# A change to a kernel

A Trainium2 kernel in Tile. Each change is traced through the code before it is run; then its result is given, and at the end why.

## The inputs

From the reference program:

~~~python
D_MODEL = 2048
BATCH = 1
SEQ = 256
DEPTH = 2
N_MEM = 256
N_MIXERS = 2
N_DIFF_LAYERS = (DEPTH + 1) // 2
N_MLA_LAYERS = DEPTH // 2
ROPE_THETA = 500000.0
Q_BLOCK = 128
EPS = 1e-6
DA_HEAD_DIM = 128
DA_HEADS = D_MODEL // (2 * DA_HEAD_DIM)
DA_ROT = DA_HEAD_DIM // 4
MLA_NOPE = 128
MLA_ROPE = 64
MLA_V = 128
MLA_HEADS = D_MODEL // MLA_V
MLA_Q_LORA = D_MODEL // 4
MLA_KV_LORA = D_MODEL // 4
CA_HEADS = 4
CA_HEAD_DIM = 128
D_FF = 4 * D_MODEL
kernel_name = "hybrid_diffattn_mla_memxattn_sqrelu"
_drawn_inputs = setup_inputs
def setup_inputs(seed: int = 0) -> dict:
    key = jax.random.key(seed)
    ks = jax.random.split(key, 22)
    D = D_MODEL
    return {
        "x": _normal(ks[0], (BATCH, SEQ, D), 1.0),
        "mem": _normal(ks[1], (BATCH, N_MEM, D), 1.0),
        "positions": jnp.broadcast_to(jnp.arange(SEQ, dtype=jnp.int32), (BATCH, SEQ)),
        "attn_norm": _gain(ks[2], (DEPTH, D)),
        "cross_norm": _gain(ks[3], (DEPTH, D)),
        "mlp_norm": _gain(ks[4], (DEPTH, D)),
        "mem_norm": _gain(ks[5], (D,)),
        "final_norm": _gain(ks[6], (D,)),
        "da_wqkv": _normal(ks[7], (N_DIFF_LAYERS, D, 3 * D), D ** -0.5),
        "da_lambda": _normal(ks[8], (N_DIFF_LAYERS, 4, DA_HEAD_DIM), 0.1),
        "da_subln": _gain(ks[9], (N_DIFF_LAYERS, 2 * DA_HEAD_DIM)),
        "da_wo": _normal(ks[10], (N_DIFF_LAYERS, D, D), D ** -0.5),
        "mla_wdown": _normal(ks[11], (N_MLA_LAYERS, D, MLA_Q_LORA + MLA_KV_LORA + MLA_ROPE), D ** -0.5),
        "mla_q_norm": _gain(ks[12], (N_MLA_LAYERS, MLA_Q_LORA)),
        "mla_kv_norm": _gain(ks[13], (N_MLA_LAYERS, MLA_KV_LORA)),
        "mla_wuq": _normal(ks[14], (N_MLA_LAYERS, MLA_Q_LORA, MLA_HEADS * (MLA_NOPE + MLA_ROPE)), MLA_Q_LORA ** -0.5),
        "mla_wukv": _normal(ks[15], (N_MLA_LAYERS, MLA_KV_LORA, MLA_HEADS * (MLA_NOPE + MLA_V)), MLA_KV_LORA ** -0.5),
        "mla_wo": _normal(ks[16], (N_MLA_LAYERS, MLA_HEADS * MLA_V, D), (MLA_HEADS * MLA_V) ** -0.5),
        "ca_wq": _normal(ks[17], (DEPTH, D, CA_HEADS * CA_HEAD_DIM), D ** -0.5),
        "ca_wkv": _normal(ks[18], (DEPTH, D, 2 * CA_HEADS * CA_HEAD_DIM), D ** -0.5),
        "ca_wo": _normal(ks[19], (DEPTH, CA_HEADS * CA_HEAD_DIM, D), (CA_HEADS * CA_HEAD_DIM) ** -0.5),
        "mlp_wup": _normal(ks[20], (DEPTH, D, D_FF), D ** -0.5),
        "mlp_wdown": _normal(ks[21], (DEPTH, D_FF, D), D_FF ** -0.5),
    }
def setup_inputs(seed=0):
    import zlib
    import numpy as np
    out = dict(_drawn_inputs(seed))
    spreads = {}
    factors = {'cross_norm': 8.0,
     'mlp_norm': 2.703,
     'mem_norm': 8.0,
     'final_norm': 2.789,
     'da_subln': 3.83,
     'mla_q_norm': 8.0,
     'mla_kv_norm': 8.0}
    for name, (base, spread) in spreads.items():
        noise = np.random.default_rng([zlib.crc32(name.encode()), seed]).standard_normal(out[name].shape)
        drawn = base * np.exp(spread * noise) if base else spread * noise
        out[name] = __import__('jax').numpy.asarray(drawn.astype(out[name].dtype))
    for name, factor in factors.items():
        out[name] = (out[name] * factor).astype(out[name].dtype)
    return out
~~~

## The kernel

This version passes the check below. Parts that the changes do not touch are left out, as marked.

~~~python
import math
from contextlib import ExitStack
import numpy as np
import concourse.bass as bass
import concourse.tile as tile
from concourse import mybir
from concourse._compat import with_exitstack
F32 = mybir.dt.float32
F32R = mybir.dt.float32r
I32 = mybir.dt.int32
AF = mybir.ActivationFunctionType
ALU = mybir.AluOpType
AX = mybir.AxisListType
P = 128
D = 2048
S = 256
NT = 2
# ... lines 18 to 25 stand in the diff
SC_DA = 1.0 / math.sqrt(128)
SC_MLA = 1.0 / math.sqrt(192)
SC_CA = 1.0 / math.sqrt(128)
DA_ROT, MLA_ROPE = 32, 64
NF = DA_ROT // 2 + MLA_ROPE // 2
G_ATTN, G_CROSS, G_MLP, G_MEM, G_Q, G_KV, G_SUB, NG = 0, 32, 64, 96, 112, 116, 120, 122
C_ID, C_MASK, C_FREQ, NC_ = 0, 128, 256, 256 + NF
@with_exitstack
def trunk(ctx, tc, x, xT, mem, memT, positions, gcols, gfinal, lam_vecs, consts, W, out):
    nc = tc.nc
    def pool(name, bufs, space=None):
        kw = {"space": space} if space else {}
        return ctx.enter_context(tc.tile_pool(name=name, bufs=bufs, **kw))
# ... lines 39 to 49 stand in the diff
        return f"{s}_{serial[0]}"
    def unit():
        return units.tile([P, 2, 4, S], F32R, tag="unit", name=nm("unit"))
# ... lines 53 to 60 stand in the diff
    class Task:
        def __init__(self, gen):
            self.gen = gen
            self.done = False
            self.waits = None
            self.ready = clock[0]
            self.serial = serial[0]
            side.append(self)
            self.step()
        def step(self):
            try:
                d = next(self.gen)
            except StopIteration:
                self.done = True
                side.remove(self)
                return
            if isinstance(d, Task):
                self.waits = d
            else:
                self.waits = None
                self.ready = clock[0] + d
        def due(self):
            if self.waits is not None:
                if not self.waits.done:
                    return math.inf
                self.waits = None
                self.ready = clock[0]
            return self.ready
    def pump():
        while True:
            now = [t for t in side if t.due() <= clock[0]]
            if not now:
                return
            min(now, key=lambda t: (t.ready, t.serial)).step()
    def need(tasks):
        for task in tasks:
            while not task.done:
                nxt = min(side, key=lambda t: (t.due(), t.serial))
                clock[0] = max(clock[0], nxt.due())
                nxt.step()
    class Held:
        def __init__(self, tile):
            self.tile = tile
            self.tasks = []
# ... lines 105 to 110 stand in the diff
        while not free_banks[0]:
            yield 0.5
        free_banks[0] -= 1
        return bank()
    def give_back():
        free_banks[0] += 1
    def mmul(o, stationary, moving, start, stop):
        n = 1
        for d in moving.shape[1:]:
            n *= d
        clock[0] += max(0.11, n / 2400 + 0.0133)
        return nc.tensor.matmul(o, stationary, moving, start=start, stop=stop)
    def flip(o, src):
        clock[0] += 0.109
        nc.tensor.transpose(o, src, ident)
    def f32(ap):
        return ap.bitcast(F32)
    def load(dst, src, queue=None):
        tc.keep_in_program_order((queue or nc.sync).dma_start(dst, src))
    stream = []
    def raw_tile():
        return wraw.tile([P, 4 * CH], F32, tag="raw", name=nm("raw"))
    def split_weights(src, width, pieces=2, loads=1, queue=None):
        raw = raw_tile()
        n = 4 * width
# ... lines 136 to 141 stand in the diff
            at = i * m % (n // 2)
            if at == 0:
                halves.append([whalf.tile([P, 2 * CH], F32R, tag=tag, name=nm(tag)) for tag in ("whi", "wlo")])
            hi, lo = (w[:, at : at + m] for w in halves[-1])
            r = raw[:, i * m : (i + 1) * m]
            nc.scalar.copy(hi, r)
            nc.vector.tensor_tensor(lo, r, f32(hi), ALU.subtract)
# ... lines 149 to 159 stand in the diff
        fill()
        got = ready.pop(0)
        fill()
        taken[0] += 1
# ... lines 164 to 187 stand in the diff
            for h, (hi, lo) in enumerate(take()):
                ready_unit(u)
                for t in range(NT):
                    part(u, h, hi, lo, t)
        if turns:
            parts = [(u, h, *w) for u in (n - 2, n - 1) for h, w in enumerate(take())]
            for u in (n - 2, n - 1):
                ready_unit(u)
            for t in range(NT):
                for p in parts:
                    part(*p, t)
        return ps
    def mm3(o, sh, sl, mh, ml, start, stop):
# ... lines 201 to 213 stand in the diff
    def split(dst, t, src):
        n = src.shape[1]
        hi = dst[:, 0, :n, t * P : (t + 1) * P]
# ... lines 217 to 223 stand in the diff
        for k in range(4):
            flip(pt[:, k * P : (k + 1) * P], src[:, k * P : (k + 1) * P])
        return pt.rearrange("p (k t) -> p k t", k=4)
    def given_unit(src, u, gcol):
        dst = Held(unit())
        rows = raw_tile().rearrange("p (k t) -> p k t", t=S)
        for k in (0, 2):
            load(rows[:, k : k + 2], src[:, 4 * u + k : 4 * u + k + 2, :])
            for i in (k, k + 1):
                raw, hi, gain = rows[:, i], dst[:, 0, i], g[:, gcol + 4 * u + i : gcol + 4 * u + i + 1]
# ... lines 234 to 236 left out
    def sum_squares(acc, src):
        junk = work.tile([P, CH], mybir.dt.bfloat16, tag="junk", name=nm("junk"), bufs=1)
        nc.scalar.activation(junk[:, : src.shape[1]], src, AF.Square, accum_out=acc)
    def rsqrt_mean(ss, n, count, extra=None):
# ... lines 241 to 244 left out
    def row_norm(ss, count):
        tot = small.tile([P, 1], F32, tag="tot", name=nm("tot"))
        nc.vector.tensor_reduce(tot, ss, AX.X, ALU.add)
        return rsqrt_mean(tot, 1, count)
    def times(r, c, keep_name):
        o = small.tile([P, 1], F32, tag="times", name=nm(keep_name))
        nc.vector.tensor_scalar(o, r, c, None, ALU.mult)
        return o
    class Stream:
# ... lines 254 to 260 stand in the diff
            xc = xs[t][:, c * CH : (c + 1) * CH]
            def task():
                sum_squares(self.ss[t][:, c : c + 1], xc)
                yield T_ADD
                pt = transpose4(xc, ps)
                split(self.units[c], t, scaled(pt, g[:, self.gcol + 4 * c : self.gcol + 4 * c + 4]))
                yield T_TURN
            self.units[c].run(task())
# ... lines 269 to 279 stand in the diff
        a, b = view[:, :, 0:half], view[:, :, half : 2 * half]
        c = cos.unsqueeze(1).broadcast_to([P, heads, half])
        s = sin.unsqueeze(1).broadcast_to([P, heads, half])
        m = [work.tile([P, heads, half], F32, tag=f"rope{i}", name=nm("rope"), padded_shape=[P, 4, 32], bufs=1) for i in range(2)]
        n = [work.tile([P, heads, half], F32, tag=f"rope{i + 2}", name=nm("rope"), padded_shape=[P, 4, 32], bufs=1) for i in range(2)]
        e = nc.gpsimd
        e.tensor_tensor(m[0], a, c, ALU.mult)
        e.tensor_tensor(m[1], b, s, ALU.mult)
        e.tensor_tensor(n[0], b, c, ALU.mult)
        e.tensor_tensor(n[1], a, s, ALU.mult)
        e.tensor_tensor(a, m[0], m[1], ALU.subtract)
        e.tensor_tensor(b, n[0], n[1], ALU.add)
    def heads_T(ps, t, scale, dst, rot=None, spare=False, given=None):
        def task():
            while given and not given():
                yield 0.5
            e = evacuate(ps, scale() if given else scale)
            if rot:
                cos, sin, heads, half = rot
                rope(e.rearrange("p (h d) -> p h d", h=heads), cos, sin, heads, half)
            yield T_ROT if rot else T_EV
            b = ps
            if spare:
                b = yield from side_bank()
            split(dst, t, transpose4(e, b))
            if spare:
                give_back()
            yield T_TURN
        dst.run(task())
    def values(ps, t, scale, dst):
        hi = dst[:, 0, 2 * t : 2 * t + 2, :].rearrange("p a b -> p (a b)")
        lo = dst[:, 1, 2 * t : 2 * t + 2, :].rearrange("p a b -> p (a b)")
        nc.scalar.activation(hi, ps, AF.Copy, scale=scale)
        nc.vector.scalar_tensor_tensor(lo, ps, scale, f32(hi), ALU.mult, ALU.subtract)
    def val(v, half, kb, lo, n):
        return v[:, half, 2 * kb : 2 * kb + 2, :].rearrange("p a b -> p (a b)")[:, lo : lo + n]
    def softmax(sb, n):
# ... lines 317 to 323 stand in the diff
                pr[:, i * w : (i + 1) * w], sb[:, i * w : (i + 1) * w], AF.Exp,
                bias=nmax[:, i : i + 1], accum_out=ssum[:, i : i + 1],
            )
        rs = small.tile([P, 4], F32, tag="rsum", name=nm("rsum"))
        nc.vector.reciprocal(rs[:, :n], ssum[:, :n])
        return pr, rs
# ... lines 330 to 336 stand in the diff
    def scores(sb, blocks, nk, t, causal):
        m = len(blocks)
        view = sb[:, : m * nk].rearrange("p (m k) -> p m k", m=m)
        masked = causal and nk == P
        if masked:
            mmul(view, identr, maskr.unsqueeze(1).broadcast_to([P, m, P]), True, False)
        for b, pairs in enumerate(blocks):
            n = len(pairs)
            for i, (q, qi, mh, ml) in enumerate(pairs):
                qs = slice(t * P, (t + 1) * P)
                end = b == m - 1 if masked else not causal
                mm3(view[:, b], q[:, 0, qi, qs], q[:, 1, qi, qs], mh, ml, i == 0 and not masked, i == n - 1 and end)
# ... lines 349 to 355 stand in the diff
            pr, rs = softmax(sb, len(heads))
            nc.vector.tensor_tensor(
                pr.rearrange("p (h k) -> p h k", k=nk), pr.rearrange("p (h k) -> p h k", k=nk),
                rs[:, : len(heads)].unsqueeze(2).broadcast_to([P, len(heads), nk]), ALU.mult,
            )
            yield T_SM
            pt = transpose4(pr, sb)
            nb = nk // P
            for p in range(heads[0] // 2, heads[-1] // 2 + 1):
                at = (2 * p - heads[0]) * nb
                src = pt[:, at : at + 2 * nb].rearrange("p (h b) q -> p h b q", b=nb)
                hi = pTs[p][:, 0, :, :nb, t * P : (t + 1) * P]
# ... lines 368 to 380 left out
        def result(p, po):
            hi = dst[:, 0, 2 * p : 2 * p + 2, :]
            src = po.rearrange("p (h q) -> p h q", h=2)
# ... lines 384 to 386 left out
        def task():
            for i in inputs:
                yield i
            blocks = []
            if causal:
                blocks.append(Task(probs(0, range(4), P)))
                yield 2.7
            for p in range(2):
                for t in range(1 if causal else 0, NT):
                    blocks.append(Task(probs(t, range(2 * p, 2 * p + 2), S)))
                    yield 1.3
            for b in blocks:
                yield b
            if causal:
                for p in range(2):
                    po = yield from side_bank()
                    for i in range(2):
                        for kb in range(2):
                            weighted(po, p, i, kb, PASSES, kb == 0, kb == 1)
                    result(p, po)
                    give_back()
                    yield 1.3
            else:
                pos_ = []
                for p in range(2):
                    pos_.append((yield from side_bank()))
                while not v():
                    yield 0.5
                for kb, passes in ((0, PASSES), (1, PASSES[:2]), (1, PASSES[2:])):
                    for p in range(2):
                        for i in range(2):
                            weighted(pos_[p], p, i, kb, passes, kb == 0 and i == 0, passes == PASSES[2:] and i == 1)
                for p in range(2):
                    result(p, pos_[p])
                    give_back()
            yield T_TURN
        dst.run(task())
    def attend_diff(q, k, v, dst, coef, subcols):
        def block(t, heads, out):
# ... lines 426 to 430 left out
            pr, rs = softmax(sb, n)
            nc.vector.tensor_tensor(rs[:, :n], rs[:, :n], coef[:, :n], ALU.mult)
            a = work.tile([P, S], F32, tag="a", name=nm("a"))
            for i in range(len(heads)):
                p0 = pr[:, 2 * i * nk : (2 * i + 1) * nk]
                p1 = pr[:, (2 * i + 1) * nk : (2 * i + 2) * nk]
# ... lines 437 to 440 left out
            pT = prob_T(a, 2, sb)
# ... lines 442 to 447 left out
            for i, h in enumerate(heads):
                for kb in range(nb):
                    blk = slice((i * nb + kb) * P, (i * nb + kb + 1) * P)
                    mm3(
                        po[:, h * S : (h + 1) * S], pT[:, 0, blk], pT[:, 1, blk],
                        val(v, 0, kb, h * S, S), val(v, 1, kb, h * S, S), kb == 0, kb == nb - 1,
                    )
        def normed(t, blocks, out):
            for b in blocks:
                yield b
            po = out[0]
            ss = small.tile([P, 2], F32, tag="ss2", name=nm("ss2"))
# ... lines 460 to 466 stand in the diff
            )
            yield T_NORM
            split(dst, t, scaled(transpose4(os, po), subcols))
            give_back()
            yield T_TURN
        def task():
            for i in q.tasks + k.tasks:
                yield i
            out = [[], []]
            b0 = Task(block(0, (0, 1), out[0]))
            yield 4.0
            b1 = Task(block(1, (0,), out[1]))
            n0 = Task(normed(0, [b0], out[0]))
            yield 4.0
            b2 = Task(block(1, (1,), out[1]))
            yield Task(normed(1, [b1, b2], out[1]))
            yield n0
        dst.run(task())
    def plan_k(name, n, width=CH, start=0):
        plan.extend((name, start + i, width) for i in range(n))
    def plan_rows(name, g):
        plan.extend((name, 4 * c + g, CH) for c in range(4))
    plan_k("da_wqkv", 24)
    for gi in range(1, 4):
        plan_rows("da_wo", gi - 1)
        if gi < 3:
            plan_k("da_wqkv", 12, start=12 * (gi + 1))
    plan_k("ca_wkv0", 4)
    plan_rows("da_wo", 3)
    def plan_cross(l):
        plan_k(f"ca_wq{l}", 4)
# ... lines 498 to 506 stand in the diff
    plan_k("mla_wdown_end", 4, 320)
    def plan_mla(gi):
        plan.append(("mla_uq_rope", gi, 256))
        plan.append(("mla_uq", gi, CH))
        plan.append(("mla_ukv", 2 * gi, CH))
        plan.append(("mla_ukv", 2 * gi + 1, CH))
# ... lines 513 to 530 left out
    for _ in range(WARM):
        nc.tensor.matmul(idle, blank[:, :P], blank, start=True, stop=True)
    acts = []
# ... lines 534 to 542 left out
    ang, turn = (
        work.tile([P, 4, 32], F32, tag=f"rope{i}", name=n, bufs=1)
# ... lines 545 to 551 left out
    def x_pieces(at, n):
        for t, c in [(t, c) for t in range(NT) for c in range(4)][at : at + n]:
            xc = xs[t][:, c * CH : (c + 1) * CH]
# ... lines 555 to 560 left out
        norm.rstd = [row_norm(norm.ss[t], D)[:, 0:1] for t in range(NT)]
# ... lines 562 to 564 left out
    def tables():
# ... lines 566 to 577 left out
        nc.vector.scalar_tensor_tensor(ang, ang, math.pi / 2.0, turn, ALU.add, ALU.add)
        nc.vector.tensor_scalar(ang, ang, PI_LE, -PI_LE, ALU.min, ALU.max)
        nc.scalar.activation(cos, ang, AF.Sin)
        lv = lamv.rearrange("p (a b) d -> p a b d", b=2)
        nc.vector.tensor_tensor(lp, lv[:, :, 0, :], lv[:, :, 1, :], ALU.mult)
        nc.vector.tensor_reduce(ls, lp, AX.X, ALU.add)
        nc.scalar.activation(ls, ls, AF.Exp)
        nc.vector.memset(coef, 1.0)
        nc.vector.tensor_tensor(coef[:, 1:2], ls[:, 1:2], ls[:, 0:1], ALU.subtract)
        nc.vector.tensor_scalar(coef[:, 1:2], coef[:, 1:2], -LAMBDA_INIT, None, ALU.add)
# ... lines 588 to 601 stand in the diff
            k = keep.tile([P, 1], F32, name=nm("memr"))
            nc.vector.tensor_copy(k, r[:, 0:1])
            mem_rstd.append(k)
    def keep2(rs, scale, tag):
        o = []
        for t in range(NT):
            k = small.tile([P, 1], F32, tag=tag, name=nm(tag), bufs=4)
            nc.vector.tensor_scalar(k, rs[t], scale, None, ALU.mult)
            o.append(k)
        return o
    def mem_keys(m):
        mk = Held(unit())
        ps = matmul_chunk(m)
# ... lines 615 to 617 left out
    def mem_values(m):
        mv = unit()
        ps = matmul_chunk(m, turns=True)
        for t in range(NT):
# ... lines 622 to 628 stand in the diff
                add_residual(t, c, ps[t])
                nxt.feed(c, t, ps[t])
        return nxt
    def project_group(o, nxt=None, each=None):
        for c in range(4):
# ... lines 634 to 636 left out
            for t in range(NT):
                add_residual(t, c, ps[t])
                if nxt:
                    nxt.feed(c, t, ps[t])
    def attention(project, attend, mid, gcol):
        held = project(0)
        last = None
        m = []
        for gi in range(4):
# ... lines 646 to 652 left out
            last = o
        mk = mem_keys(m)
        nxt = Stream(gcol)
        project_group(last, nxt)
        return nxt, m, mk
    def cross(l, norm, m, mk):
# ... lines 659 to 661 left out
        ps = matmul_chunk(a)
        for t in range(NT):
            heads_T(ps[t], t, rq[t], q)
        o = Held(unit())
        mv = []
        attend4(
            lambda h, nk: [(q, h, mk[:, 0, h, :], mk[:, 1, h, :])], q.tasks + mk.tasks,
            lambda: mv[0] if mv else None, o, False,
        )
        mv.append(mem_values(m))
        return project_out([o], G_MLP + 16 * l)
    def mlp(l, norm, gnext):
# ... lines 674 to 709 stand in the diff
    hooks[2] = lambda: x_pieces(0, 1)
    hooks[3] = lambda: x_pieces(1, 1)
    hooks[4] = lambda: x_pieces(2, 2)
# ... lines 713 to 715 left out
    def project_diff(gi):
        q, k, v = Held(unit()), Held(unit()), unit()
        for i, dst in enumerate((q, k)):
            ps = matmul_chunk(acts)
# ... lines 720 to 724 left out
        ps = matmul_chunk(acts)
# ... lines 726 to 733 left out
    )
    norm = cross(0, norm, m, mk)
    norm = mlp(0, norm, G_ATTN + 16)
    acts = norm.done()
    rk = keep2(norm.rstd, 1.0, "r1")
    hm = MLA_ROPE // 2
    krope = Held(half_unit())
    LAT = 3 * P
    def latent_piece(es, at, ps, lo, n):
        for t in range(NT):
            nc.scalar.activation(es[t][:, at : at + n], ps[t][:, lo : lo + n], AF.Copy, scale=rk[t])
    def latent(es, gcol):
        dst = Held(unit())
        rs = []
        def task(t):
            yield T_EV
            b = yield from side_bank()
            split(dst, t, scaled(transpose4(es[t], b), g[:, gcol : gcol + 4]))
            give_back()
            yield T_TURN
        for t in range(NT):
            ss = small.tile([P, 1], F32, tag="ssl", name=nm("ssl"))
            sum_squares(ss, es[t])
# ... lines 757 to 765 stand in the diff
    latent_piece(eq, LAT, ps, 0, CH - LAT)
    latent_piece(ekv, 0, ps, CH - LAT, 2 * LAT - CH)
    cq, rs = latent(eq, G_Q)
    rq = keep2(rs, SC_MLA, "rq")
    ps = matmul_chunk(acts, 320)
# ... lines 771 to 777 stand in the diff
    ckv, rs = latent(ekv, G_KV)
    rkv = keep2(rs, 1.0, "rkv")
    def shared_key():
# ... lines 781 to 785 left out
        b = yield from side_bank()
        for t in range(NT):
            pt = b[:, 2 * t * P : 2 * (t + 1) * P]
# ... lines 789 to 794 left out
    def project_latent(gi):
        qr, q, k, v = Held(half_unit()), Held(unit()), Held(unit()), unit()
        ps = matmul_chunk([cq], 256)
        def rotated(ps):
# ... lines 799 to 805 left out
            for t in range(NT):
                pt = b[:, 2 * t * P : 2 * (t + 1) * P]
# ... lines 808 to 814 left out
        ps = matmul_chunk([cq])
# ... lines 816 to 819 left out
        ps = matmul_chunk([ckv])
        for t in range(NT):
            heads_T(ps[t], t, rkv[t], k, spare=True)
        ps = matmul_chunk([ckv])
# ... lines 824 to 826 left out
    def attend_latent(held, o):
        qr, q, k, v = held
        attend4(
            lambda h, nk: [
                (q, h, k[:, 0, h, :nk], k[:, 1, h, :nk]),
                (qr, h // 2, krope[:, 0, h % 2, :nk], krope[:, 1, h % 2, :nk]),
            ],
            qr.tasks + q.tasks + k.tasks + krope.tasks, v, o, True,
        )
    norm, m, mk = attention(project_latent, attend_latent, lambda gi: None, G_CROSS + 16)
    norm = cross(1, norm, m, mk)
# ... lines 838 to 844 stand in the diff
        if c < 3:
            nc.gpsimd.tensor_tensor(xs[t][:, cc], xs[t][:, cc], gf[:, cc], ALU.mult)
            return
        r = row_norm(ss[t], D)
        for i in (3, 0, 1, 2):
            cc = slice(i * CH, (i + 1) * CH)
            y = xs[t][:, cc]
            if i == 3:
                nc.vector.scalar_tensor_tensor(y, y, r[:, 0:1], gf[:, cc], ALU.mult, ALU.mult)
            elif i == 2:
                nc.vector.tensor_scalar(y, y, r[:, 0:1], None, ALU.mult)
# ... lines 856 to 862 stand in the diff
    K, N = w.shape
    a = w.reshape(K // CH, 4, P, N // width, width)
    a = a.transpose(3, 0, 2, 1, 4)
    return np.ascontiguousarray(a).reshape(-1, P, 4 * width)
def _pack_down(w):
    return np.concatenate([_pack(b) for b in np.split(w, MLP_BLOCKS)])
def _layout(i):
    f = {k: np.asarray(v) for k, v in i.items()}
# ... lines 871 to 890 left out
    cols = np.concatenate([np.arange(m * D + gi * CH, m * D + (gi + 1) * CH) for gi in range(4) for m in range(3)])
# ... lines 892 to 928 left out
~~~

## The check

Each version is built for the chip and then run in the instruction-level simulator with its race detector on. The run must end, and the outputs must be finite and agree with the reference within bounds. A version can fail by a data race, a semaphore race, a deadlock, NaN or inf, wrong values, a read of memory that it has not written, or a refusal by the build. The simulator fills memory that was never written with NaN and refuses most reads of bytes that still belong to an earlier tile. Tile gives a tile its slot at its first write; tiles of one tag take their slots in the order in which the code first writes them, while other ready work may be reordered; a deadlock over slots is found when the kernel is built.

## Change 1, to the kernel above

~~~diff
--- before.py
+++ after.py
@@ -18,8 +18,9 @@
 CH = 512
 EPS = 1e-6
 WARM = 16
-RAWS = 4
-MLP_BLOCKS = 4
+RAWS = 6
+MLP_BLOCKS = 8
+SEVEN = (1, 3, 5, 7)
 T_EV, T_TURN, T_ROT, T_SM, T_SQ, T_ADD, T_NORM = 2.6, 2.6, 9.0, 6.5, 4.4, 2.2, 4.5
 NEG = -1.0e30
 LAMBDA_INIT = 0.8 - 0.6 * math.exp(-0.3 * 0)
@@ -39,11 +40,10 @@
     keep = pool("keep", 1)
     wraw = pool("wraw", RAWS)
     whalf = pool("whalf", 4)
-    units = pool("units", 10)
+    units = pool("units", 11)
     work = pool("work", 2)
-    small = pool("small", 6)
-    ps_mm = pool("ps_mm", 4, bass.MemoryType.PSUM)
-    ps_ax = pool("ps_ax", 4, bass.MemoryType.PSUM)
+    small = pool("small", 3)
+    banks = pool("banks", 8, bass.MemoryType.PSUM)
     serial = [0]
     def nm(s):
         serial[0] += 1
@@ -53,8 +53,7 @@
     def half_unit():
         return units.tile([P, 2, 2, S], F32R, tag="half", name=nm("half"), bufs=3)
     def bank(tag="ax"):
-        p = ps_mm if tag == "mm" else ps_ax
-        return p.tile([P, CH], F32, tag=tag, name=nm(tag))
+        return banks.tile([P, CH], F32, tag="bank", name=nm(tag))
     clock = [0.0]
     side = []
     free_banks = [4]
@@ -105,6 +104,8 @@
         def run(self, gen):
             self.tasks.append(Task(gen))
             return self
+        def get(self, half, kk, t):
+            return self.tile[:, half, kk, t * P : (t + 1) * P]
         def __getitem__(self, i):
             return self.tile[i]
     def side_bank():
@@ -136,6 +137,8 @@
         m = n // loads
         for i in range(loads):
             load(raw[:, i * m : (i + 1) * m], src[:, i * m : (i + 1) * m], queue)
+        return halves_of(raw, n, pieces)
+    def halves_of(raw, n=4 * CH, pieces=2):
         m = n // pieces
         halves = []
         for i in range(pieces):
@@ -149,11 +152,15 @@
         return halves
     plan = []
     ready = []
-    AHEAD = 3
+    AHEAD = 4
     def fill():
         while len(ready) < AHEAD and plan:
-            name, i, width = plan.pop(0)
-            ready.append(split_weights(W[name][i, :, : 4 * width], width))
+            job = plan.pop(0)
+            if callable(job):
+                ready.append(job())
+            else:
+                name, i, width = job
+                ready.append(split_weights(W[name][i, :, : 4 * width], width))
     taken = [0]
     hooks = {}
     def take():
@@ -164,24 +171,22 @@
         if taken[0] in hooks:
             hooks[taken[0]]()
         return got
+    def unit_part(o, a, h, hi, lo, t, first, last):
+        width = o.shape[-1]
+        for k in range(2):
+            kk = 2 * h + k
+            ah, al = a.get(0, kk, t), a.get(1, kk, t)
+            wh = hi[:, k * width : (k + 1) * width]
+            wl = lo[:, k * width : (k + 1) * width]
+            mmul(o, ah, wh, first and kk == 0, False)
+            mmul(o, ah, wl, False, False)
+            mmul(o, al, wh, False, last and kk == 3)
+        pump()
     def matmul_chunk(acts, width=CH, turns=False):
         ps = [bank("mm") for _ in range(NT)]
         n = len(acts)
         def part(u, h, hi, lo, t):
-            o = ps[t][:, :width]
-            a = acts[u]
-            for k in range(2):
-                kk = 2 * h + k
-                first = u == 0 and kk == 0
-                last = u == n - 1 and kk == 3
-                ah = a[:, 0, kk, t * P : (t + 1) * P]
-                al = a[:, 1, kk, t * P : (t + 1) * P]
-                wh = hi[:, k * width : (k + 1) * width]
-                wl = lo[:, k * width : (k + 1) * width]
-                mmul(o, ah, wh, first, False)
-                mmul(o, ah, wl, False, False)
-                mmul(o, al, wh, False, last)
-            pump()
+            unit_part(ps[t][:, :width], acts[u], h, hi, lo, t, u == 0, u == n - 1)
         def ready_unit(u):
             need(acts[u].tasks)
         for u in range(n - 2 if turns else n):
@@ -201,13 +206,13 @@
         mmul(o, sh, mh, start, False)
         mmul(o, sh, ml, False, False)
         mmul(o, sl, mh, False, stop)
-    const = keep.tile([P, NC_], F32, name="const")
+    const = work.tile([P, NC_], F32, tag="ev", name="const", padded_shape=[P, CH], bufs=4)
     g = keep.tile([P, NG], F32, name="g")
     pos = keep.tile([P, NT], I32, name="pos")
-    lamv = work.tile([P, 4, P], F32, tag="ev", name="lamv", bufs=6)
+    lamv = work.tile([P, 4, P], F32, tag="ev", name="lamv", bufs=4)
     xs = [keep.tile([P, D], F32, name=f"x{t}") for t in range(NT)]
-    ident = const[:, C_ID : C_ID + P]
     identr = keep.tile([P, P], F32R, name="identr")
+    ident = f32(identr)
     maskr = keep.tile([P, P], F32R, name="maskr")
     mhalf = keep.tile([P, 1], F32, name="mhalf")
     nc.vector.memset(mhalf, -0.5)
@@ -217,7 +222,7 @@
         nc.scalar.copy(hi, src)
         nc.vector.tensor_tensor(dst[:, 1, :n, t * P : (t + 1) * P], src, f32(hi), ALU.subtract)
     def scaled(src, cols):
-        tmp = work.tile([P, 4, P], F32, tag="xg", name=nm("xg"))
+        tmp = work.tile([P, 4, P], F32, tag="xg", name=nm("xg"), bufs=1)
         nc.vector.tensor_tensor(tmp, src, cols.unsqueeze(2).broadcast_to([P, 4, P]), ALU.mult)
         return tmp
     def transpose4(src, pt):
@@ -254,7 +259,7 @@
         def __init__(self, gcol):
             self.gcol = gcol
             self.units = {}
-            self.ss = [small.tile([P, 4], F32, tag="ss", name=nm("ss")) for _ in range(NT)]
+            self.ss = [small.tile([P, 4], F32, tag="ss", name=nm("ss"), bufs=6) for _ in range(NT)]
         def feed(self, c, t, ps):
             if c not in self.units:
                 self.units[c] = Held(unit())
@@ -269,11 +274,66 @@
         def done(self):
             self.rstd = [row_norm(self.ss[t], D)[:, 0:1] for t in range(NT)]
             return [self.units[c] for c in range(4)]
+    class Forms(Stream):
+        def __init__(self, gcol):
+            super().__init__(gcol)
+            self.raw = [raw_tile().rearrange("p (k t) -> p k t", t=P) for _ in range(NT)]
+            self.forms = {}
+        def form(self, key):
+            if key not in self.forms:
+                self.forms[key] = Held(unit().rearrange("p a k (h t) -> p a (k h) t", t=P))
+            return self.forms[key]
+        def halves(self, key, x, src):
+            f = self.form(key)
+            hi = f[:, 0, 4 * x : 4 * x + 4]
+            nc.scalar.copy(hi, src)
+            nc.vector.tensor_tensor(f[:, 1, 4 * x : 4 * x + 4], src, f32(hi), ALU.subtract)
+        def feed(self, c, t, ps):
+            xc = xs[t][:, c * CH : (c + 1) * CH]
+            def task():
+                sum_squares(self.ss[t][:, c : c + 1], xc)
+                yield T_ADD
+                pt = transpose4(xc, ps)
+                rows = self.raw[t][:, 4 * c : 4 * c + 4]
+                cols = g[:, self.gcol + 4 * c : self.gcol + 4 * c + 4]
+                nc.vector.tensor_tensor(rows, pt, cols.unsqueeze(2).broadcast_to([P, 4, P]), ALU.mult)
+                self.halves((t, c // 2), c % 2, rows)
+                yield T_TURN
+            self.form((t, c // 2)).run(task())
+        def sums(self):
+            for key in [(t, h) for t in range(NT) for h in range(2)]:
+                for task in self.forms[key].tasks:
+                    yield task
+            for x in range(2):
+                a11, a12, a21, a22 = (self.raw[t][:, 8 * h + 4 * x : 8 * h + 4 * x + 4] for t in range(NT) for h in range(2))
+                for key, o, p, q, op in (
+                    ("s1", a22, a21, a22, ALU.add), ("s3", a21, a11, a21, ALU.subtract),
+                    ("s2", a22, a22, a11, ALU.subtract), ("s4", a12, a12, a22, ALU.subtract),
+                ):
+                    nc.vector.tensor_tensor(o, p, q, op)
+                    self.halves(key, x, o)
+                yield T_TURN
+        def done(self):
+            self.rstd = [row_norm(self.ss[t], D)[:, 0:1] for t in range(NT)]
+            keys = ("s1", "s2", "s3", "s4")
+            task = Task(self.sums())
+            for key in keys:
+                self.form(key).tasks.append(task)
+            return self
+        def unit_of(self, u):
+            return FormUnit(self, u)
+    class FormUnit:
+        def __init__(self, forms, u):
+            self.tiles = [forms.form((t, u // 2)) for t in range(NT)]
+            self.at = 4 * (u % 2)
+            self.tasks = [k for f in self.tiles for k in f.tasks]
+        def get(self, half, kk, t):
+            return self.tiles[t][:, half, self.at + kk]
     def add_residual(t, c, ps):
         xc = xs[t][:, c * CH : (c + 1) * CH]
         nc.vector.tensor_tensor(xc, xc, ps, ALU.add)
     def evacuate(ps, scale):
-        e = work.tile([P, CH], F32, tag="ev", name=nm("ev"), bufs=6)
+        e = work.tile([P, CH], F32, tag="ev", name=nm("ev"), bufs=4)
         nc.scalar.activation(e[:, : ps.shape[1]], ps, AF.Copy, scale=scale)
         return e
     def rope(view, cos, sin, heads, half):
@@ -317,7 +377,7 @@
         w = CH // n
         nmax = small.tile([P, 4], F32, tag="nmax", name=nm("nmax"))
         ssum = small.tile([P, 4], F32, tag="ssum", name=nm("ssum"))
-        pr = work.tile([P, CH], F32, tag="p", name=nm("p"), bufs=3)
+        pr = work.tile([P, CH], F32, tag="p", name=nm("p"), bufs=4)
         nc.vector.tensor_reduce(nmax[:, :n], sb.rearrange("p (n k) -> p n k", n=n), AX.X, ALU.max, negate=True)
         for i in range(n):
             nc.scalar.activation(
@@ -330,7 +390,7 @@
     def prob_T(src, n, pt):
         for i in range(n):
             flip(pt[:, i * P : (i + 1) * P], src[:, i * P : (i + 1) * P])
-        o = work.tile([P, 2, CH], F32R, tag="pT", name=nm("pT"), padded_shape=[P, 2, 4 * S])
+        o = raw_tile().bitcast(F32R)[:, : 2 * CH].rearrange("p (a c) -> p a c", a=2)
         nc.scalar.copy(o[:, 0, : n * P], pt[:, : n * P])
         nc.vector.tensor_tensor(o[:, 1, : n * P], pt[:, : n * P], f32(o[:, 0, : n * P]), ALU.subtract)
         return o
@@ -349,7 +409,7 @@
             if causal and not masked:
                 mmul(view[:, b, t * P :], identr, maskr, False, True)
     def attend4(score_pairs, inputs, v, dst, causal):
-        pTs = [work.tile([P, 2, 2, 2, S], F32R, tag="pT", name=nm("pT")) for _ in range(2)]
+        pTs = [raw_tile().bitcast(F32R).rearrange("p (a b c d) -> p a b c d", a=2, b=2, c=2) for _ in range(2)]
         def probs(t, heads, nk):
             sb = yield from side_bank()
             scores(sb, [score_pairs(h, nk) for h in heads], nk, t, causal)
@@ -460,7 +520,7 @@
             for h in range(2):
                 sum_squares(ss[:, h : h + 1], po[:, h * S : (h + 1) * S])
             r = rsqrt_mean(ss, 2, S)
-            os = work.tile([P, CH], F32, tag="p", name=nm("os"), bufs=3)
+            os = work.tile([P, CH], F32, tag="p", name=nm("os"), bufs=4)
             nc.vector.tensor_tensor(
                 os.rearrange("p (h d) -> p h d", h=2), po.rearrange("p (h d) -> p h d", h=2),
                 r[:, 0:2].unsqueeze(2).broadcast_to([P, 2, S]), ALU.mult,
@@ -498,9 +558,113 @@
         plan_k(f"ca_wkv{l}", 4, start=4)
         plan_k(f"ca_wo{l}", 4)
     def plan_mlp(l):
-        for b in range(MLP_BLOCKS):
-            plan_k(f"mlp_wup{l}", 16, start=16 * b)
-            plan_k(f"mlp_wdown{l}", 16, start=16 * b)
+        plan.extend(j for item in mlp_lines[l] for j in item.jobs)
+    class Chunk:
+        def __init__(self, l, kind, blocks, c):
+            self.kind, self.blocks, self.c = kind, blocks, c
+            if kind == "up":
+                self.all = [(f"mlp_wup{l}", 4 * (2 * blocks[0] + c) + u, CH) for u in range(4)]
+            else:
+                self.all = [(f"mlp_wdown{l}", 8 * b + 2 * c + u, CH) for b in blocks for u in range(2)]
+        def items(self):
+            return [Item(self, u, [job]) for u, job in enumerate(self.all)]
+    class Item:
+        def __init__(self, of, u, jobs):
+            self.of, self.u, self.jobs = of, u, jobs
+    class Seven:
+        ORDER = ("p1", "p5"), ("p3", "p7", "p6", "p2", "p4")
+        A = {"p1": (0, 0), "p2": (0, 1), "p3": "s4", "p4": (1, 1), "p5": "s1", "p6": "s2", "p7": "s3"}
+        def __init__(self, l, b):
+            self.l, self.b = l, b
+            self.raw = {}
+            self.banks = {}
+        def fetch(self, i, j, x):
+            raw = raw_tile()
+            load(raw, W[f"mlp_wup{self.l}"][4 * (2 * self.b + j) + 2 * i + x])
+            return raw
+        def job(self, p, x):
+            def run():
+                r = self.raw
+                if p == "p1":
+                    r["11"] = o = self.fetch(0, 0, x)
+                elif p == "p5":
+                    o = self.fetch(0, 1, x)
+                    nc.vector.tensor_tensor(o, o, r.pop("11"), ALU.subtract)
+                elif p == "p3":
+                    r["22"] = o = self.fetch(1, 1, x)
+                elif p == "p7":
+                    r["t3"] = o = self.fetch(0, 1, x)
+                    nc.vector.tensor_tensor(o, r.pop("22"), o, ALU.subtract)
+                elif p == "p6":
+                    r["t2"] = o = self.fetch(0, 0, x)
+                    nc.vector.tensor_tensor(o, r.pop("t3"), o, ALU.add)
+                elif p == "p2":
+                    r["21"] = o = self.fetch(1, 0, x)
+                else:
+                    o = r.pop("t2")
+                    nc.vector.tensor_tensor(o, o, r.pop("21"), ALU.subtract)
+                return halves_of(o)
+            return run
+        def items(self):
+            return [Item(self, (p, x), [self.job(p, x)]) for group in self.ORDER for x in range(2) for p in group]
+        def products(self, a, u, copied, out):
+            p, x = u
+            form = a.form(self.A[p])
+            need(form.tasks)
+            if x == 0:
+                self.banks[p] = bank("pr")
+            o = self.banks[p]
+            for h, (hi, lo) in enumerate(take()):
+                for k in range(2):
+                    kk = 4 * x + 2 * h + k
+                    wh, wl = (w[:, k * CH : (k + 1) * CH] for w in (hi, lo))
+                    mmul(o, form[:, 0, kk], wh, kk == 0, False)
+                    mmul(o, form[:, 0, kk], wl, False, False)
+                    mmul(o, form[:, 1, kk], wh, False, kk == 7)
+                pump()
+            if x == 0:
+                return
+            def add(o, p, q, op=ALU.add):
+                nc.vector.tensor_tensor(o, p, q, op)
+            c, b = copied, self.banks
+            if p in ("p1", "p5"):
+                c[p] = work.tile([P, CH], F32, tag="p", name=nm(p), bufs=4)
+                nc.scalar.copy(c[p], o)
+            elif p == "p6":
+                u2, c12 = (work.tile([P, CH], F32, tag="p", name=nm("u"), bufs=4) for _ in range(2))
+                add(u2, b["p6"], c["p1"])
+                add(c["p5"], b["p7"] if False else u2, c["p5"])
+                add(c12, b["p3"], c["p5"])
+                out(0, 1, c12)
+                add(c["p5"], b["p7"], c["p5"])
+                out(1, 1, c["p5"])
+                add(u2, b["p7"], u2)
+                c["u3"] = u2
+            elif p == "p2":
+                add(c["p1"], b["p2"], c["p1"])
+                out(0, 0, c["p1"])
+            elif p == "p4":
+                add(c["u3"], c["u3"], b["p4"], ALU.subtract)
+                out(1, 0, c["u3"])
+    def mlp_line(l):
+        def up(b):
+            return [i for c in range(2) for i in Chunk(l, "up", [b], c).items()]
+        def down(blocks):
+            return [i for c in range(4) for i in Chunk(l, "down", blocks, c).items()]
+        line = up(0)
+        waiting = [0]
+        for b in SEVEN:
+            rest = down(waiting) + (up(b + 1) if b < 7 else [])
+            seven = Seven(l, b).items()
+            i = 0
+            for k, item in enumerate(rest):
+                while i < len(seven) and i * (len(rest) - 3) / len(seven) <= k:
+                    line.append(seven[i])
+                    i += 1
+                line.append(item)
+            waiting = [b, b + 1] if b < 7 else [b]
+        return line + down(waiting)
+    mlp_lines = {l: mlp_line(l) for l in range(2)}
     plan_cross(0)
     plan_mlp(0)
     plan_k("mla_wdown", 8, 3 * P)
@@ -588,14 +752,14 @@
         nc.vector.tensor_copy(coef[:, 3:4], coef[:, 1:2])
         for i in range(2):
             nc.vector.tensor_scalar(gsub[:, 2 * i : 2 * i + 2], g[:, G_SUB : G_SUB + 2], 1.0 - LAMBDA_INIT, None, ALU.mult)
-        nc.scalar.copy(identr, ident)
+        nc.scalar.copy(identr, const[:, C_ID : C_ID + P])
         nc.scalar.copy(maskr, const[:, C_MASK : C_MASK + P])
     mem_rstd = []
     def mem_norm():
         for t in range(NT):
-            ss = small.tile([P, 4], F32, tag="ss", name=nm("ss"))
+            ss = small.tile([P, 4], F32, tag="ss", name=nm("ss"), bufs=6)
             for c in range(4):
-                mt = work.tile([P, CH], F32, tag="xg", name=nm("memrow"), padded_shape=[P, 4 * P])
+                mt = work.tile([P, CH], F32, tag="xg", name=nm("memrow"), padded_shape=[P, 4 * P], bufs=1)
                 load(mt, mem[t * P : (t + 1) * P, c * CH : (c + 1) * CH])
                 sum_squares(ss[:, c : c + 1], mt)
             r = row_norm(ss, D)
@@ -622,7 +786,7 @@
             values(ps[t], t, mem_rstd[t], mv)
         return mv
     def project_out(acts_o, gcol):
-        nxt = Stream(gcol)
+        nxt = Forms(gcol)
         for c in range(4):
             ps = matmul_chunk(acts_o)
             for t in range(NT):
@@ -674,36 +838,71 @@
         a = norm.done()
         rstd = keep2(norm.rstd, 1.0, "r1")
         hid = {}
-        def up(b):
-            hid[b] = []
-            for c in range(4):
-                dst = Held(unit())
-                ps = matmul_chunk(a)
-                def task(t, ps, dst):
-                    r = work.tile([P, CH], F32, tag="ev", name=nm("ev"), bufs=6)
-                    nc.scalar.activation(r, ps, AF.Relu, scale=rstd[t])
-                    nc.gpsimd.tensor_tensor(r, r, r, ALU.mult)
-                    yield T_SQ
-                    split(dst, t, transpose4(r, ps))
-                    yield T_TURN
-                for t in range(NT):
-                    dst.run(task(t, ps[t], dst))
-                hid[b].append(dst)
-        def down(b, nxt=None):
-            for c in range(4):
-                ps = matmul_chunk(hid[b], turns=nxt is not None and c == 3)
-                for t in range(NT):
-                    add_residual(t, c, ps[t])
+        chunk = {}
+        copied = {}
+        def out(b, c, t, r, spare, wait):
+            if (b, c) not in hid:
+                hid[b, c] = Held(unit())
+            dst = hid[b, c]
+            def task():
+                nc.scalar.activation(r, r, AF.Relu, scale=rstd[t]) if spare is None else None
+                nc.gpsimd.tensor_tensor(r, r, r, ALU.mult)
+                yield wait
+                pt = yield from side_bank()
+                split(dst, t, transpose4(r, pt))
+                yield T_TURN
+                give_back()
+            dst.run(task())
+        def finish_chunk(of, ps, nxt):
+            for t in range(NT):
+                if of.kind == "up":
+                    r = work.tile([P, CH], F32, tag="ev", name=nm("ev"), bufs=4)
+                    nc.scalar.activation(r, ps[t], AF.Relu, scale=rstd[t])
+                    out(of.blocks[0], of.c, t, r, ps[t], T_SQ)
+                else:
+                    add_residual(t, of.c, ps[t])
                     if nxt is not None:
-                        nxt(c, t, ps[t])
-        for b in range(MLP_BLOCKS):
-            up(b)
-            if b < MLP_BLOCKS - 1:
-                down(b)
+                        nxt(of.c, t, ps[t])
+        def acts_of(of):
+            if of.kind == "up":
+                return [a.unit_of(u) for u in range(4)]
+            return [hid[b, c] for b in of.blocks for c in range(2)]
+        def run(line, nxt=None):
+            for item in line:
+                of = item.of
+                if isinstance(of, Seven):
+                    of.products(
+                        a, item.u, copied,
+                        lambda t, c, r, b=of.b: out(b, c, t, r, None, T_SQ + 3.0),
+                    )
+                    continue
+                n = len(of.all)
+                if nxt is not None and of.c == 3:
+                    if item.u == 0:
+                        finish_chunk(of, matmul_chunk(acts_of(of), turns=True), nxt)
+                    continue
+                if item.u == 0:
+                    chunk["ps"] = [bank("mm") for _ in range(NT)]
+                    chunk["acts"] = acts_of(of)
+                act = chunk["acts"][item.u]
+                need(act.tasks)
+                for h, (hi, lo) in enumerate(take()):
+                    for t in range(NT):
+                        unit_part(chunk["ps"][t], act, h, hi, lo, t, item.u == 0, item.u == n - 1)
+                if item.u == n - 1:
+                    finish_chunk(of, chunk["ps"], nxt)
+        line = mlp_lines[l]
+        tail = sum(len(i.of.all) == 2 and i.of.kind == "down" and i.of.blocks == [7] for i in line if not isinstance(i.of, Seven))
+        limit = free_banks[0] - 1
+        free_banks[0] -= limit
+        run(line[:-tail])
+        def last(nxt):
+            free_banks[0] += limit
+            run(line[-tail:], nxt)
         if gnext is None:
-            return down
+            return last
         nxt = Stream(gnext)
-        down(b, nxt.feed)
+        last(nxt.feed)
         return nxt
     da_scales = []
     hooks[1] = lambda: load(const, consts)
@@ -757,9 +956,9 @@
             rs.append(rsqrt_mean(ss, 1, CH)[:, 0:1])
             dst.run(task(t))
         return dst, rs
-    def latent_rows():
-        return [work.tile([P, CH], F32, tag="ev", name=nm("lat"), bufs=6) for _ in range(NT)]
-    eq, ekv = latent_rows(), latent_rows()
+    def latent_rows(tag):
+        return [work.tile([P, CH], F32, tag=tag, name=nm("lat"), bufs=4) for _ in range(NT)]
+    eq, ekv = latent_rows("ev"), latent_rows("p")
     ps = matmul_chunk(acts, LAT)
     latent_piece(eq, 0, ps, 0, LAT)
     ps = matmul_chunk(acts, LAT)
@@ -771,7 +970,7 @@
     latent_piece(ekv, 2 * LAT - CH, ps, 0, 2 * P)
     ropes = []
     for t in range(NT):
-        e = work.tile([P, 2, P], F32, tag="kr", name=nm("kr"))
+        e = work.tile([P, 2, P], F32, tag="a", name=nm("kr"))
         nc.vector.memset(e, 0.0)
         nc.scalar.activation(e[:, 0, 0:64], ps[t][:, 2 * P : 2 * P + 64], AF.Copy, scale=rk[t])
         ropes.append(e)
@@ -838,7 +1037,7 @@
     down = mlp(1, norm, None)
     gf = f32(unit()).rearrange("p a b c -> p (a b c)")
     load(gf, gfinal)
-    ss = [small.tile([P, 4], F32, tag="ss", name=nm("ss")) for _ in range(NT)]
+    ss = [small.tile([P, 4], F32, tag="ss", name=nm("ss"), bufs=6) for _ in range(NT)]
     def finish(c, t, ps):
         cc = slice(c * CH, (c + 1) * CH)
         sum_squares(ss[t][:, c : c + 1], xs[t][:, cc])
@@ -856,7 +1055,7 @@
             else:
                 nc.scalar.activation(y, y, AF.Copy, scale=r[:, 0:1])
             nc.sync.dma_start(out[t * P : (t + 1) * P, cc], y)
-    down(MLP_BLOCKS - 1, finish)
+    down(finish)
 def _pack(w, cols=None, width=CH):
     if cols is not None:
         w = w[:, cols]
~~~

### Trace

1. The hunks in order.
 - Constants: `RAWS` 4 to 6, `MLP_BLOCKS` 4 to 8, `SEVEN`.
 - Pools: `units` 10 to 11, `small` 6 to 3, two PSUM pools of 4 become `banks` of 8 under tag "bank".
 - `Held.get`; `halves_of` cut out of `split_weights`; `AHEAD` 3 to 4; callable plan jobs.
 - `unit_part` cut out of `matmul_chunk`.
 - `const` moves into an "ev" slot; `ident` becomes a view of `identr`; "ev" 6 to 4, "xg" 2 to 1, "p" 3 to 4; "pT" tiles become raw tiles.
 - `Forms`/`FormUnit`: new activation layout in "unit" tiles plus two raw tiles.
 - `Chunk`, `Item`, `Seven`, `mlp_line`: a seven-product scheme for blocks 1, 3, 5, 7.
 - `project_out` uses `Forms`; `mlp` is rewritten around `run(line)`; "kr" goes to "a"; `ekv` goes to "p"; `down(finish)`.

2. Weight indices. `_pack` gives index column chunk * (K/512) + K unit. For up, `4 * (2 * blocks[0] + c) + u` with b=7, c=1, u=3 is 63, the last of 64. For down, each of 8 blocks has 1024 rows, so 2 units by 4 chunks: `8 * b + 2 * c + u` ends at 56+6+1 = 63. `fetch(1,1,1)` for b=7 is 4*15+3 = 63. In range and matched to the packing.

3. Do the seven products give the right result? The sums build S1 = A21+A22 in a22, S3 = A11-A21 in a21, S2 = S1-A11 in a22 and S4 = A12-S2 in a12. The (1,1) and (0,1) forms were split in `feed`, before the overwrite. Weights: p5 B12-B11, p7 B22-B12, p6 T3+B11 = T2, p4 T2-B21. The output code gives C12 = P1+P6+P5+P3, C22 = P1+P6+P5+P7, C11 = P1+P2, C21 = P1+P6+P7-P4. That is the Winograd scheme; the key `r["11"]` is not mixed between x values because p5 x=0 precedes p1 x=1. The algebra holds.

4. Operands: `add(u2, b["p6"], c["p1"])` has one PSUM and one SBUF input, and so do the other bank adds. The Trainium skill's PSUM page allows one PSUM tensor input per VectorE instruction. In the output tasks GpSimd touches only `r`, an SBUF tile.

5. PSUM slots. Group two holds p3, p7, p6, p2, p4: 5 banks. A chunk holds 2. `limit = free_banks[0] - 1` leaves one side bank. 5+2+1 = 8, equal to `banks`. At entry the attention tasks have given their banks back, since `project_out` needed their outputs. This closes.

6. Identity: `ident = f32(identr)` is written by `nc.scalar.copy(identr, const[...])` in `tables`. `heads_T` with `rot` waits on `given`, and its `rope` reads `cos`, also made in `tables`. The call site of `tables` is left out, so the exact order is not visible; nothing printed shows a flip before it.

7. Space: +8 KiB of units, +16 of raw, -16 of "pT", -4 "ev", -2 "xg", +2 "p", -2 "kr", about -1.2 from `const`, and less for `small`. Net growth is near zero, and the full total cannot be formed from the printed lines.

8. Unit slots. How many "unit" tiles are live in the MLP? `form` calls `unit()` for each key. Keys (t,h) are 4, and s1 to s4 are 4. Each view has 8 groups of 128 columns per half, so all eight are full tiles. `Seven.A` reads (0,0), (0,1), (1,1) and s1 to s4 in each of blocks 1, 3, 5 and 7; the plain up chunks read all four (t,h) forms, last in block 6. So 8 of 11 slots stay held until late in the line; 3 remain for `hid`.

9. First trip, b=1: `rest = down([0]) + up(2)`, 8+8 = 16 items, and 14 seven items enter at i*13/14 <= k. `hid[0,0]` and `hid[0,1]` come first: 10 tiles. down([0]) ends at k=7 and frees them. p6 x=1 is i=11, before k=11: `out(0, 1, c12)` makes `hid[1,1]`, tile 9. up(2) c=0 ends at k=11 and p2 x=1 (i=12) enters before k=12: these make `hid[2,0]` and `hid[1,0]`, tiles 10 and 11. up(2) c=1 ends at k=15 and makes `hid[2,1]`: the twelfth live tile, with 11 slots.

10. Can anything release before `hid[2,1]` is written? `waiting = [b, b + 1]` is [1, 2], and `down([1,2])` reads `hid[1,0]` in all four chunks c=0..3. Each chunk orders its units (1,0), (1,1), (2,0), (2,1). Could the scheduler run the u=0 matmuls of all chunks first? Weight halves stop it. `whalf` has 4 slots per tag and each job writes 2 halves, in code order. The c=0 u=3 job waits on `hid[2,1]` and holds 2; c=1 u=3 then holds the other 2. The c=2 halves can get no slot, so the c=2 and c=3 reads of `hid[1,0]` and `hid[1,1]` never come. The same reads hold `hid[2,0]`.

11. Do the forms free a slot instead? Block 3's products and block 4's up chunks still read them, and their weights lie behind the same `whalf` queue: only some seven p1/p5 jobs interleave before it stops. No release is possible. The middle trip b=3 has the same peak: down([1,2]) is 16 items, p6 x=1 enters near k=17 after it ends, then two units of block 3 and two of block 4 make 12 again. The last trip b=7 makes only `hid[7,*]` and would fit.

12. Remaining: raw tiles. Forms hold 2 of 6 until `sums`, a Seven holds at most 2 between jobs plus one being fetched; `sums` does not depend on the later weights. "p" holds p1, p5, u2, c12: 4 of 4, released by the output tasks. These close.

13. Weighing: the indices, algebra, operands and banks hold. The unit tag needs 12 live tiles in 11 slots, and the release depends on the tile that is waiting; this is met on any order, while the kernel is built. A space refusal is possible but not shown. The forecast is a deadlock over slots.

Verdict before the run: it deadlocks (chance of passing: 10 in 100).

### Result

The version deadlocked.

~~~text
DeadlockException: Deadlock detected!
Tile unit_1109_5762 (needed by I-5819, InstTensorCopy from kernel.py::222) is waiting for a slot of tag 'unit' of pool 'units' (bufs=11); all of that tag's slots are held by unit_1060_5480, unit_1067_5523, unit_1075_5558, unit_829_4253, unit_831_4257, unit_849_4367, unit_851_4371, unit_866_4440, unit_867_4441, unit_868_4442, unit_869_4443.
Tile whi_1138_5900 (needed by I-5902, InstTensorCopy from kernel.py::150) is waiting for a slot of tag 'whi' of pool 'whalf' (bufs=4); all of that tag's slots are held by whi_1126_5835, whi_1128_5839, whi_1133_5877, whi_1135_5881.
Tile raw_1172_6088 (needed by I-6089, InstDMACopy from kernel.py::130) is waiting for a slot of tag 'raw' of pool 'wraw' (bufs=6); all of that tag's slots are held by raw_1137_5897, raw_1142_5932, raw_1148_5956, raw_1155_5994, raw_1160_6028, raw_1166_6052.
If the tiles on a line above must be live at the same time, raise bufs= for their tag or give some of them another tag.
  line 1125, in kernel: nc, arrays = build(*_layout(inputs))
  line 1120, in build: with tile.TileContext(nc, schedule_with_timeline_sim=True) as tc, tc.manual_schedule(engines={mybir.EngineType.PE}):
~~~

## Trying a fix

Steps 9 and 10 found it: the message's unit_1109_5762 is the twelfth live unit against bufs=11, the held ones being eight forms and three hidden tiles. The whi and raw lines follow from it. A repair must house one hidden tile elsewhere; the three "half" slots idle through the MLP.

~~~diff
--- before.py
+++ after.py
@@ -109,4 +109,7 @@
         def __getitem__(self, i):
             return self.tile[i]
+    class Pair(Held):
+        def get(self, half, kk, t):
+            return self.tile[kk // 2][:, half, kk % 2, t * P : (t + 1) * P]
     def side_bank():
         while not free_banks[0]:
@@ -843,5 +846,5 @@
         def out(b, c, t, r, spare, wait):
             if (b, c) not in hid:
-                hid[b, c] = Held(unit())
+                hid[b, c] = Pair([half_unit(), half_unit()]) if b % 2 == 0 and c == 1 else Held(unit())
             dst = hid[b, c]
             def task():
@@ -850,5 +853,10 @@
                 yield wait
                 pt = yield from side_bank()
-                split(dst, t, transpose4(r, pt))
+                turned = transpose4(r, pt)
+                if isinstance(dst, Pair):
+                    for i in range(2):
+                        split(dst.tile[i], t, turned[:, 2 * i : 2 * i + 2])
+                else:
+                    split(dst, t, turned)
                 yield T_TURN
                 give_back()
~~~

Each even block's second hidden chunk now fills two of three "half" slots, so the peak is eight forms plus three hidden units, exactly 11. Consecutive pairs do not overlap, because the down chunks reading one end before the next is written. No space is added. The unit count has no slack, and the "p" slots, PSUM banks, later MLA part and accuracy of the seven products are still untested; passing is somewhat more likely than not. Chance of passing: 62 in 100.

The patched version passed the check.

The run confirms that the slot fault is gone and that the left-out uses of `half` leave room for the two tiles; it was not run on a chip. The patch cures the fault. Pairing, the seven products and `bufs=11` stay. It gives up single-tile storage for four of the sixteen hidden tiles: each of their row blocks takes two `split` calls. The sentence before the patch that a repair "must house one hidden tile elsewhere" is too strict: a repair may also lower the number of tiles live together or raise `bufs`, where the space allows it. Ending the pairing in `waiting = [b, b + 1]` is one such place, not tested.

## Why change 1 failed

Tiles of one tag that must live together need that many slots, as the message's own advice says. The code sets the number: `Seven.A` and the plain up chunks keep all eight forms in use, and `waiting = [b, b + 1]` makes each column chunk of the paired down read four hidden tiles.

Before the change `Stream` held 4 units and `hid[b]` 4, within 10, since `down(b)` ran before the next `up`.

On a chip. The build stops while the instructions are being ordered, so no program exists and nothing reaches a chip.

The trace in hindsight. Steps 8 to 10 decided it.

One detail of step 10 is false: "c=1 u=3 then holds the other 2". The held halves 1126, 1128 and 1133, 1135 are two jobs that follow each other by name, and the next raw is 1137. Jobs for c=1 u=0 to u=2 would lie between. The message's `tc.manual_schedule(engines={mybir.EngineType.PE})` makes it likely that the matmuls stay in written order, so c=1 does not run past the blocked job. The conclusion stands.

Step 6 rested on left-out lines about `tables`, and step 7 left the total unformed. The failing run did not reach the algebra of step 3. The patched version leaves the lines of all three steps as they were and passes, so the weights, the identity and the space hold for the check.

To carry over. When a change makes tiles of one tag live longer, or lets a consumer read more of them, take each first write of such a tile and count it together with the tiles of that tag whose last use cannot come before it. Compare the count with `bufs` of the tag.
